# Attention phase: layout and storage of the low-part key operand, placement of the sample score buffer, and the event that hands the shared buffer to the gates

A Trainium2 kernel in Tile, reviewed for correctness before it was run.

## The reference

~~~python
import math
import jax, jax.numpy as jnp
from jax import lax
import numpy as np
D_MODEL = 1024
BATCH = 1
SEQ = 512
DEPTH = 1
DEC_BATCH = 1
DEC_SEQ = 32
PAST_LEN = 512
CHUNK = 64
Q_BLOCK = 128
DA_HEADS = 8
DA_HD = 64
DA_V = 2 * DA_HD
LRU_W = D_MODEL
LRU_BLOCKS = 8
LRU_BW = LRU_W // LRU_BLOCKS
CONV_W = 4
LRU_C = 8.0
XA_HEADS = 4
XA_HD = 256
N_MEM = 256
N_BUCKETS = 32
MAX_DISTANCE = 128
D_FF = ((8 * D_MODEL + 3 * 256 - 1) // (3 * 256)) * 256
N_BRANCH = 3
EPS = 1e-6
DA_QK_W = DA_HEADS * 2 * DA_HD
DA_V_W = DA_HEADS * DA_V
XA_W = XA_HEADS * XA_HD
IN_SPLITS = (DA_QK_W, 2 * DA_QK_W, 2 * DA_QK_W + DA_V_W, 2 * DA_QK_W + DA_V_W + LRU_W, 2 * DA_QK_W + DA_V_W + 2 * LRU_W)
IN_W = 2 * DA_QK_W + DA_V_W + 2 * LRU_W + XA_W
kernel_name = "hybrid_diffattn_rglru_streaming_step"
def rms_norm(x, g):
    x32 = x.astype(jnp.float32)
    y = x32 * lax.rsqrt(jnp.mean(x32 * x32, axis=-1, keepdims=True) + EPS)
    return (y * g.astype(jnp.float32)).astype(x.dtype)
def rel_bucket(rel):
    half = N_BUCKETS // 2
    max_exact = half // 2
    n = jnp.abs(rel)
    nf = jnp.maximum(n, 1).astype(jnp.float32)
    large = max_exact + (jnp.log(nf / max_exact) / math.log(MAX_DISTANCE / max_exact) * (half - max_exact)).astype(jnp.int32)
    large = jnp.minimum(large, half - 1)
    return jnp.where(rel > 0, half, 0) + jnp.where(n < max_exact, n, large)
def rel_bias(q_pos, k_pos, rel_table):
    b = rel_bucket(k_pos[None, :] - q_pos[:, None])
    return jnp.moveaxis(rel_table[b], -1, 0).astype(jnp.float32)
def diff_attention(q, k, v, q_pos, k_pos, rel_table, lam, subln_g, lambda_init):
    logits = jnp.einsum("bqhcd,bkhcd->bhcqk", q, k).astype(jnp.float32) * (DA_HD ** -0.5)
    logits = logits + rel_bias(q_pos, k_pos, rel_table)[None, :, None]
    visible = (k_pos[None, :] // CHUNK) <= (q_pos[:, None] // CHUNK)
    logits = jnp.where(visible, logits, -1e30)
    p = jax.nn.softmax(logits, axis=-1)
    w = p[:, :, 0] - lam * p[:, :, 1]
    out = jnp.einsum("bhqk,bkhe->bqhe", w.astype(v.dtype), v)
    return rms_norm(out, subln_g) * (1.0 - lambda_init)
def blocked_queries(attend, q, q_pos):
    B, S = q.shape[:2]
    nb = S // Q_BLOCK
    qb = jnp.moveaxis(q.reshape((B, nb, Q_BLOCK) + q.shape[2:]), 1, 0)
    pb = q_pos.reshape(nb, Q_BLOCK)
    out = lax.map(lambda a: attend(a[0], a[1]), (qb, pb))
    return jnp.moveaxis(out, 0, 1).reshape((B, S) + out.shape[3:])
def lru_combine(left, right):
    a_l, b_l = left
    a_r, b_r = right
    return a_l * a_r, a_r * b_l + b_r
def rglru_branch(xb, gb, conv_state, h0, conv_w, conv_b, w_rg_a, b_rg_a, w_rg_x, b_rg_x, rg_lambda):
    B, S, _ = xb.shape
    xpad = jnp.concatenate([conv_state.astype(xb.dtype), xb], axis=1)
    xc = conv_b + sum(xpad[:, j:j + S] * conv_w[j] for j in range(CONV_W))
    new_conv = xpad[:, -(CONV_W - 1):]
    xh = xc.reshape(B, S, LRU_BLOCKS, LRU_BW)
    r = jax.nn.sigmoid((jnp.einsum("bsni,nij->bsnj", xh, w_rg_a).reshape(B, S, LRU_W) + b_rg_a).astype(jnp.float32))
    i = jax.nn.sigmoid((jnp.einsum("bsni,nij->bsnj", xh, w_rg_x).reshape(B, S, LRU_W) + b_rg_x).astype(jnp.float32))
    log_a = -LRU_C * r * jax.nn.softplus(-rg_lambda.astype(jnp.float32))
    a = jnp.exp(log_a)
    mult = jnp.sqrt(-jnp.expm1(2.0 * log_a))
    u = mult * (i * xc.astype(jnp.float32))
    u = u.at[:, 0].add(a[:, 0] * h0.astype(jnp.float32))
    _, h = lax.associative_scan(lru_combine, (a, u), axis=1)
    out = h.astype(xb.dtype) * jax.nn.gelu(gb)
    return out, new_conv, h[:, -1]
def memory_kv(mem, g, w_mem_kv):
    B, M, _ = mem.shape
    kv = (rms_norm(mem, g) @ w_mem_kv).reshape(B, M, 2, XA_HEADS, XA_HD)
    return kv[:, :, 0], kv[:, :, 1]
def cross_attention(q, mem_k, mem_v):
    logits = jnp.einsum("bqhd,bmhd->bhqm", q, mem_k).astype(jnp.float32) * (XA_HD ** -0.5)
    p = jax.nn.softmax(logits, axis=-1)
    return jnp.einsum("bhqm,bmhd->bqhd", p.astype(mem_v.dtype), mem_v)
def layer_forward(x, pos, past_k, past_v, past_pos, conv_state, h0, mem_k, mem_v, rel_table, lp, lambda_init):
    B, S, _ = x.shape
    h = rms_norm(x, lp["norm_mix"])
    q, k, v, xb, gb, qc = jnp.split(h @ lp["w_in"], IN_SPLITS, axis=-1)
    q = q.reshape(B, S, DA_HEADS, 2, DA_HD)
    k = k.reshape(B, S, DA_HEADS, 2, DA_HD)
    v = v.reshape(B, S, DA_HEADS, DA_V)
    if past_k is None:
        k_all, v_all, k_pos = k, v, pos
    else:
        k_all = jnp.concatenate([past_k.astype(k.dtype), k], axis=1)
        v_all = jnp.concatenate([past_v.astype(v.dtype), v], axis=1)
        k_pos = jnp.concatenate([past_pos, pos])
    lam = (jnp.exp(jnp.sum(lp["lambda_q1"] * lp["lambda_k1"]).astype(jnp.float32))
           - jnp.exp(jnp.sum(lp["lambda_q2"] * lp["lambda_k2"]).astype(jnp.float32)) + lambda_init)
    def attend(qq, pp):
        return diff_attention(qq, k_all, v_all, pp, k_pos, rel_table, lam, lp["subln_g"], lambda_init)
    if S > Q_BLOCK:
        a_out = blocked_queries(attend, q, pos)
    else:
        a_out = attend(q, pos)
    if conv_state is None:
        conv_state = jnp.zeros((B, CONV_W - 1, LRU_W), xb.dtype)
        h0 = jnp.zeros((B, LRU_W), jnp.float32)
    b_out, new_conv, h_last = rglru_branch(xb, gb, conv_state, h0, lp["conv_w"], lp["conv_b"], lp["w_rg_a"],
                                           lp["b_rg_a"], lp["w_rg_x"], lp["b_rg_x"], lp["rg_lambda"])
    c_out = cross_attention(qc.reshape(B, S, XA_HEADS, XA_HD), mem_k.astype(x.dtype), mem_v.astype(x.dtype))
    ya = a_out.reshape(B, S, DA_V_W) @ lp["w_proj_a"]
    yb = b_out @ lp["w_proj_b"]
    yc = c_out.reshape(B, S, XA_W) @ lp["w_proj_c"]
    gates = jax.nn.sigmoid((h @ lp["w_gate"] + lp["b_gate"]).astype(jnp.float32)).astype(x.dtype)
    gates = gates.reshape(B, S, N_BRANCH, D_MODEL)
    merged = gates[:, :, 0] * ya + gates[:, :, 1] * yb + gates[:, :, 2] * yc
    x = x + merged @ lp["w_out"]
    h2 = rms_norm(x, lp["norm_ffn"])
    g_ff, u_ff = jnp.split(h2 @ lp["w_ffn_in"], 2, axis=-1)
    x = x + (jax.nn.silu(g_ff) * u_ff) @ lp["w_ffn_out"]
    return x, k, v, new_conv, h_last
def setup_inputs(seed: int = 0) -> dict:
    key = jax.random.key(seed)
    ks = jax.random.split(key, 40)
    f32 = jnp.float32
    nrm = lambda i, shape, s: jax.random.normal(ks[i], shape, f32) * s
    gain = lambda i, shape: 1.0 + 0.05 * jax.random.normal(ks[i], shape, f32)
    u = jax.random.uniform(ks[39], (DEPTH, LRU_W), f32, 0.9, 0.999)
    s = u ** (1.0 / LRU_C)
    return {
        "x_prompt": nrm(0, (BATCH, SEQ, D_MODEL), 1.0),
        "x_sample": nrm(1, (DEC_BATCH, DEC_SEQ, D_MODEL), 1.0),
        "mem_prompt": nrm(2, (BATCH, N_MEM, D_MODEL), 1.0),
        "cache_k": nrm(3, (DEPTH, DEC_BATCH, PAST_LEN, DA_HEADS, 2, DA_HD), 1.0),
        "cache_v": nrm(4, (DEPTH, DEC_BATCH, PAST_LEN, DA_HEADS, DA_V), 1.0),
        "state_conv": nrm(5, (DEPTH, DEC_BATCH, CONV_W - 1, LRU_W), 1.0),
        "state_lru": nrm(6, (DEPTH, DEC_BATCH, LRU_W), 0.5),
        "cache_mem_k": nrm(7, (DEPTH, DEC_BATCH, N_MEM, XA_HEADS, XA_HD), 1.0),
        "cache_mem_v": nrm(8, (DEPTH, DEC_BATCH, N_MEM, XA_HEADS, XA_HD), 1.0),
        "rel_table": nrm(9, (N_BUCKETS, DA_HEADS), 0.5),
        "norm_mix": gain(10, (DEPTH, D_MODEL)),
        "w_in": nrm(11, (DEPTH, D_MODEL, IN_W), D_MODEL ** -0.5),
        "lambda_q1": nrm(12, (DEPTH, DA_HD), 0.1),
        "lambda_k1": nrm(13, (DEPTH, DA_HD), 0.1),
        "lambda_q2": nrm(14, (DEPTH, DA_HD), 0.1),
        "lambda_k2": nrm(15, (DEPTH, DA_HD), 0.1),
        "subln_g": gain(16, (DEPTH, DA_V)),
        "conv_w": nrm(17, (DEPTH, CONV_W, LRU_W), CONV_W ** -0.5),
        "conv_b": nrm(18, (DEPTH, LRU_W), 0.01),
        "w_rg_a": nrm(19, (DEPTH, LRU_BLOCKS, LRU_BW, LRU_BW), LRU_BW ** -0.5),
        "b_rg_a": nrm(20, (DEPTH, LRU_W), 0.01),
        "w_rg_x": nrm(21, (DEPTH, LRU_BLOCKS, LRU_BW, LRU_BW), LRU_BW ** -0.5),
        "b_rg_x": nrm(22, (DEPTH, LRU_W), 0.01),
        "rg_lambda": jnp.log(s / (1.0 - s)),
        "norm_mem": gain(23, (DEPTH, D_MODEL)),
        "w_mem_kv": nrm(24, (DEPTH, D_MODEL, 2 * XA_W), D_MODEL ** -0.5),
        "w_proj_a": nrm(25, (DEPTH, DA_V_W, D_MODEL), DA_V_W ** -0.5),
        "w_proj_b": nrm(26, (DEPTH, LRU_W, D_MODEL), LRU_W ** -0.5),
        "w_proj_c": nrm(27, (DEPTH, XA_W, D_MODEL), XA_W ** -0.5),
        "w_gate": nrm(28, (DEPTH, D_MODEL, N_BRANCH * D_MODEL), D_MODEL ** -0.5),
        "b_gate": nrm(29, (DEPTH, N_BRANCH * D_MODEL), 0.01),
        "w_out": nrm(30, (DEPTH, D_MODEL, D_MODEL), D_MODEL ** -0.5),
        "norm_ffn": gain(31, (DEPTH, D_MODEL)),
        "w_ffn_in": nrm(32, (DEPTH, D_MODEL, 2 * D_FF), D_MODEL ** -0.5),
        "w_ffn_out": nrm(33, (DEPTH, D_FF, D_MODEL), D_FF ** -0.5),
        "norm_final": gain(34, (D_MODEL,)),
    }
def reference(x_prompt, x_sample, mem_prompt, cache_k, cache_v, state_conv, state_lru, cache_mem_k, cache_mem_v,
              rel_table, norm_mix, w_in, lambda_q1, lambda_k1, lambda_q2, lambda_k2, subln_g, conv_w, conv_b,
              w_rg_a, b_rg_a, w_rg_x, b_rg_x, rg_lambda, norm_mem, w_mem_kv, w_proj_a, w_proj_b, w_proj_c,
              w_gate, b_gate, w_out, norm_ffn, w_ffn_in, w_ffn_out, norm_final):
    past_len = cache_k.shape[2]
    pos_p = jnp.arange(x_prompt.shape[1], dtype=jnp.int32)
    past_pos = jnp.arange(past_len, dtype=jnp.int32)
    pos_s = past_len + jnp.arange(x_sample.shape[1], dtype=jnp.int32)
    xp, xs = x_prompt, x_sample
    kp_l, vp_l, cp_l, hp_l, mkp_l, mvp_l = [], [], [], [], [], []
    ks_l, vs_l, cs_l, hs_l = [], [], [], []
    for l in range(DEPTH):
        lambda_init = 0.8 - 0.6 * math.exp(-0.3 * l)
        lp = dict(norm_mix=norm_mix[l], w_in=w_in[l], lambda_q1=lambda_q1[l], lambda_k1=lambda_k1[l],
                  lambda_q2=lambda_q2[l], lambda_k2=lambda_k2[l], subln_g=subln_g[l], conv_w=conv_w[l],
                  conv_b=conv_b[l], w_rg_a=w_rg_a[l], b_rg_a=b_rg_a[l], w_rg_x=w_rg_x[l], b_rg_x=b_rg_x[l],
                  rg_lambda=rg_lambda[l], w_proj_a=w_proj_a[l], w_proj_b=w_proj_b[l], w_proj_c=w_proj_c[l],
                  w_gate=w_gate[l], b_gate=b_gate[l], w_out=w_out[l], norm_ffn=norm_ffn[l],
                  w_ffn_in=w_ffn_in[l], w_ffn_out=w_ffn_out[l])
        mk, mv = memory_kv(mem_prompt, norm_mem[l], w_mem_kv[l])
        xp, kp, vp, cp, hp = layer_forward(xp, pos_p, None, None, None, None, None, mk, mv, rel_table, lp, lambda_init)
        kp_l.append(kp); vp_l.append(vp); cp_l.append(cp); hp_l.append(hp); mkp_l.append(mk); mvp_l.append(mv)
        xs, ks_, vs_, cs_, hs_ = layer_forward(xs, pos_s, cache_k[l], cache_v[l], past_pos, state_conv[l],
                                               state_lru[l], cache_mem_k[l], cache_mem_v[l], rel_table, lp, lambda_init)
        ks_l.append(ks_); vs_l.append(vs_); cs_l.append(cs_); hs_l.append(hs_)
    y_prompt = rms_norm(xp, norm_final)
    y_sample = rms_norm(xs, norm_final)
    return (y_prompt, y_sample,
            jnp.stack(kp_l), jnp.stack(vp_l), jnp.stack(cp_l), jnp.stack(hp_l), jnp.stack(mkp_l), jnp.stack(mvp_l),
            jnp.stack(ks_l), jnp.stack(vs_l), jnp.stack(cs_l), jnp.stack(hs_l))
_drawn_inputs = setup_inputs
def setup_inputs(seed=0):
    import zlib
    import numpy as np
    out = dict(_drawn_inputs(seed))
    spreads = {}
    factors = {'lambda_q2': 200.0, 'b_rg_a': 24.986, 'b_rg_x': 8.0, 'b_gate': 30.167, 'lambda_q1': 2.773}
    for name, (base, spread) in spreads.items():
        noise = np.random.default_rng([zlib.crc32(name.encode()), seed]).standard_normal(out[name].shape)
        drawn = base * np.exp(spread * noise) if base else spread * noise
        out[name] = __import__('jax').numpy.asarray(drawn.astype(out[name].dtype))
    for name, factor in factors.items():
        out[name] = (out[name] * factor).astype(out[name].dtype)
    return out
~~~

## The kernel before

This version passed the check below.

Parts that the change does not touch are left out, as marked.

~~~python
import heapq
import math
from contextlib import ExitStack
import concourse.bass as bass
import concourse.tile as tile
from concourse import mybir
from concourse._compat import with_exitstack
F32 = mybir.dt.float32
F32R = mybir.dt.float32r
I32 = mybir.dt.int32
AF = mybir.ActivationFunctionType
OP = mybir.AluOpType
AX = mybir.AxisListType
PSUM = bass.MemoryType.PSUM
DRAM = bass.MemoryType.DRAM
P = 128
D = 1024
KD = D // P
TP = 512
TS = 32
T = TP + TS
HT = T // 2
NMEM = 256
DFF = 2816
HEADS = 8
PAST = 512
LC = 548
EPS = 1e-6
LAMBDA_INIT = 0.8 - 0.6 * math.exp(-0.3 * 0)
REL_LO = -(PAST + TS - 1)
REL_N = 127 - REL_LO + 1
BIG = 3.0e38
VEC_ROWS = [("conv_w", 32), ("conv_b", 8), ("b_rg_a", 8), ("b_rg_x", 8), ("rg_lambda", 8),
            ("norm_ffn", 8), ("b_gate", 24), ("state_lru", 8), ("state_conv", 24), ("norm_mem", 8),
            ("norm_mix", 8), ("norm_final", 8), ("subln_g", 1)]
VOFF = {}
# ... lines 37 to 40 left out
NVEC = _o
class Flow:
# ... lines 43 to 65 left out
    def dep(self, *aps):
        return max([self.now] + [self.when(a) for a in aps if hasattr(a, "tensor")])
    def charge(self, eng, cost, out, ins, port=False, lat=180.0):
        t = max(self.free[eng], self.free["port"] if port else 0.0, self.dep(*ins)) + cost
        self.free[eng] = t
# ... lines 71 to 104 left out
    def run(self, main):
        wait = None
        alive = True
        while alive or self.heap or self.blocked:
# ... lines 109 to 117 left out
            if alive and not callable(wait):
                t.append(wait)
            if not t:
                if not alive and not self.blocked:
# ... lines 122 to 155 left out
def hybrid_step(ctx: ExitStack, tc, io):
    nc = tc.nc
    op = lambda name, **kw: ctx.enter_context(tc.tile_pool(name=name, **kw))
# ... lines 159 to 170 left out
    S = {}
    def tl(pool, shape, dt, tag, bufs=1):
        return pool.tile(shape, dt, name=tag, tag=tag, bufs=bufs)
    def tu(pool, shape, dt, tag):
        uniq[0] += 1
        return pool.tile(shape, dt, name=f"{tag}{uniq[0]}", tag=f"{tag}{uniq[0]}", bufs=1)
    NB = {"acc": 2, "side": 4, "raw": 2, "wh": 3, "wl": 3, "t1": 4}
    for k_, n_ in NB.items():
        fl.bufs(k_, n_)
    def slot_tile(pool, shape, dt, tag):
        return pool.tile(shape, dt, name=tag, tag=tag, bufs=NB[tag])
# ... lines 182 to 219 left out
    def GT(out, a, b, o):
        nc.gpsimd.tensor_tensor(out, a, b, op=o)
        return fl.charge("G", 80 + 2.2 * nfree(out), out, (a, b), True)
    def LO(out, a, hi):
        return VT(out, a, f(hi), OP.subtract)
    def GS(out, a, s1, s2, o1, o2=None):
# ... lines 226 to 237 left out
    def dma(out, in_, nbytes):
# ... lines 239 to 243 left out
        return t + 2200
    def MM(out, lhsT, rhs, start, stop):
        nc.tensor.matmul(out, lhsT=lhsT, rhs=rhs, start=start, stop=stop)
        n = nfree(out)
# ... lines 248 to 269 left out
    LATE = [("gb", 0), ("gb", 1), "lru", ("qc", 0), ("yb", 0), ("gb", 2), ("qc", 1), ("yb", 1), ("gb", 3),
# ... lines 271 to 279 left out
    LAST, OTHERS = 3, 3
    FF_PARTS = [(0, 8), (8, 8), (16, 6)]
# ... lines 282 to 288 left out
    NQ = 2
# ... lines 290 to 402 left out
    ones_d = tl(const, [P, 1], F32, "ones_d")
    nc.vector.memset(onesm, 1.0 / P)
    nc.vector.memset(ones_d, 1.0 / D)
    vec = tl(const, [P, NVEC], F32, "vec")
    bgh = tl(const, [P, 24], F32, "bgh")
# ... lines 408 to 416 left out
    def rsqrt_(v, pool):
        shape = list(v.shape)
        y = tu(pool, shape, F32, "rsy")
        t = tu(pool, shape, F32, "rst")
        hv = tu(pool, shape, F32, "rsh")
        VS(y.bitcast(I32), v.bitcast(I32), -0.5, float(0x5f3759df), OP.mult, OP.add)
        VS(hv, v, -0.5, None, OP.mult)
# ... lines 424 to 441 left out
    def row_norm(pool, sqs, n, rb, ev, late=None):
        blocks = [(i, min(P, n - i * P)) for i in range((n + P - 1) // P)]
        full = n // P
        v = tu(pool, [P, len(blocks)], F32, "rs")
        if full < len(blocks):
            nc.vector.memset(v[:, full:], 1.0)
        banks = len(blocks) if len(sqs) > 1 else 1
        yield from fl.take(*["side"] * banks)
        pss = [side_tile() for _ in range(banks)]
        for a, sq in enumerate(sqs):
            if a:
                yield from fl.get(late)
            for i, r in blocks:
                MM(pss[i % banks][:r, i:i + 1], sq[:, i * P:i * P + r], ones_d, a == 0, a == len(sqs) - 1)
        yield fl.now + 100
        for i, r in blocks if banks > 1 else [(slice(0, full), P)] + blocks[full:]:
            ps = pss[i % banks if banks > 1 else 0]
            cols = i if isinstance(i, slice) else slice(i, i + 1)
            t = VS(v[:r, cols], ps[:r, cols], EPS, None, OP.add)
        for _ in pss:
# ... lines 462 to 468 left out
        for i, r in blocks:
            o = (i % 4) * P
            MM(pss[i // 4][:, o:o + r], y[:r, i:i + 1].to_broadcast([r, P]), ident[:r, :r], True, True)
        if rb is None:
            S[ev, "bank"] = pss[0]
# ... lines 474 to 481 left out
    def start_mem(sp):
# ... lines 483 to 486 left out
        for q in range(4):
            td.append(dma(memT[:, 2 * q:2 * q + 2], io["mem"][:, 2 * q:2 * q + 2], 262144))
            if q == 0:
                fl.set("mem dma 0")
# ... lines 491 to 501 left out
        for k in range(KD):
            yield from fl.take("msj")
            s_ = slot_tile(sp, [P, NMEM], F32, "msj")
            t = A(s_ if k else sq, memT[:, k], AF.Square)
            yield t
            if k:
                t = VT(sq, sq, s_, OP.add)
            fl.give("msj", t)
        yield t
# ... lines 511 to 513 left out
    def start_x(sp):
        xT = tl(sp, [P, KD, T], F32, "xT")
        td = []
        for q in range(4):
            yield from fl.get(("sent", 1 + q))
            td.append(dma(xT[:, 2 * q:2 * q + 2], io["x"][:, 2 * q:2 * q + 2], 557056))
            if q == 0:
                dma(ident, io["c_ident"], 65536)
        sq = tl(sp, [P, T], F32, "xsq")
        for k in range(KD):
            yield td[k // 2]
            yield from fl.take("xsj")
            s_ = slot_tile(sp, [P, T], F32, "xsj")
            t = A(s_ if k else sq, xT[:, k], AF.Square)
            yield t
            if k:
                t = VT(sq, sq, s_, OP.add)
            fl.give("xsj", t)
        yield t
        rbx = tl(sp, [P, T], F32, "rbx")
        yield from row_norm(sp, [sq], T, rbx, "rbx")
        def normalise(k):
            yield VX(xT[:, k], xT[:, k], vcol("norm_mix", k), rbx, OP.mult, OP.mult)
            yield A(hh[:, k], xT[:, k])
            fl.set(("h", k), LO(hl[:, k], xT[:, k], hh[:, k]))
        yield from fl.get("rbx")
        for k in range(KD):
            fl.spawn(member("start", normalise(k)), fl.now + 1500 * k)
    def start_vecs(sp):
# ... lines 543 to 554 left out
        for o in range(0, REL_N, 512):
            n = min(512, REL_N - o)
            p2 = side_tile()
            MM(p2[:HEADS, :n], rt, oh[:, o:o + n], True, True)
            pb.append((o, n, p2))
        yield fl.now + 100
        for o, n, p2 in pb:
# ... lines 562 to 570 left out
        VT(lp, lv[:, 0:4:2], lv[:, 1:4:2], OP.mult)
        nc.vector.tensor_reduce(ls, lp, AX.X, OP.add)
        yield fl.free["V"] + 400
        A(ls, ls, AF.Exp)
        VX(nlam, ls[:, 1:2], -LAMBDA_INIT, ls[:, 0:1], OP.add, OP.subtract)
        nc.vector.memset(sgn, 1.0)
        for m_ in (32, 96):
            VC(sgn[m_:m_ + 32], nlam[m_:m_ + 32])
# ... lines 579 to 600 left out
    def mem_evac(sp, c, j):
        def go(acc):
# ... lines 603 to 607 left out
            kf2 = S["mkf", c]
            if fl.ev.get("rbm", BIG) <= fl.now and fl.free["V"] < fl.now + 600:
                t = VT(kf2[:, j], acc[:, 0, :NMEM], S["rbm"], OP.mult)
                give_acc(t)
# ... lines 612 to 623 left out
    def mem_values(c):
# ... lines 625 to 629 left out
        for b in range(2):
            seq = [(a, k) for a in range(2) for k in range(KD)]
            for a, k in seq:
                yield from fl.get(("wvl" if a else "wvh", i, k * NQ // KD))
                for x in (memh, meml) if a == 0 else (memh,):
                    MM(acc[:, b, :256], x[k][:, b * P:(b + 1) * P], (wl if a else wh)[:, k],
                       x is memh and (a, k) == seq[0], (a, k) == seq[-1])
                yield None
        fl.give(("wv", i % 2))
        def go():
            yield from fl.get("rbm")
            cs = slice(c * 256, (c + 1) * 256)
            for b in range(2):
                t = A(S["mnat"][:, b, cs], acc[:, b, :256], scale=S["rbm", "rows"][:, b:b + 1])
            give_acc(t)
            yield t
            dma(mv_d[c], S["mnat"][:, :, cs], 262144)
        fl.spawn(member("start", go()), fl.now + 60)
    def main_mem(sp):
        for c in range(4):
            for j in range(2):
                yield from gemm([(c_mem[c], j, mem_evac(sp, c, j))], S["memh"], S["meml"], n=NMEM,
                                need=(lambda k: ("memx", k)) if c == j == 0 else None)
        for c in range(4):
            yield from fl.get(("wvh", c_mem[4 + c], 0))
            yield from mem_values(c)
    ah = al = None
    def mem_out():
        nonlocal ah, al
        ah = tl(actp, [P, KD, T], F32R, "ah")
        al = tl(actp, [P, KD, T], F32R, "al")
        fl.set("mem out")
        yield None
    def bias_ap(h, rel0, nq, nk):
        s = bvd[h]
        return bass.AP(tensor=s.tensor, offset=s.offset + rel0 - REL_LO, ap=[[REL_N - 1, nq], [1, nk]])
    def spread(hs):
        n = hs.stop - hs.start
        dma(bvd[hs].rearrange("h p n -> p h n"), bv1[None, hs].to_broadcast([P, n, REL_N]), n * P * REL_N * 8)
    def cs_(p):
        return slice(p * 256, (p + 1) * 256)
    MB = {"kcT": (0, 1024), "bs": (2048, T), "qpad": (2048 + 2 * T, 256)}
    def mb(tag, p):
        o, n = MB[tag]
        o += (p % 2) * n
        return S["mb"][:, o:o + n]
    def pair_setup(at, p):
        cs = cs_(p)
        hs = slice(2 * p, 2 * p + 2)
        yield from fl.take("qpad")
        S["qpad", p] = mb("qpad", p).rearrange("p (j q) -> p j q", j=2)
        nc.vector.memset(S["qpad", p], 0.0)
        fl.set(("qpad", p), fl.now + 300)
        yield from fl.get("bv")
        if p == 0:
            spread(hs)
        yield from fl.take("kcT", "bs")
        for j in range(2):
            h = 2 * p + j
            yield from fl.take("b4")
            b = slot_tile(at, [P, TP], F32, "b4")
            t = dma(b, bias_ap(h, -384, P, TP), 262144)
            S["b4", p, j] = b
            fl.set(("b4", p, j), t + 300)
            fl.spawn(member("attn", mask_tile(b, t)))
        kcT = mb("kcT", p).rearrange("p (j t) -> p j t", j=2)
        dma(kcT, io["cache_k"][hs].rearrange("h p t -> p h t"), 524288)
        bs = mb("bs", p)
        for j in range(2):
            for m_ in range(2):
                r = (2 * j + m_) * TS
                t = dma(bs[r:r + TS], bias_ap(2 * p + j, -PAST, TS, T), TS * T * 4)
        yield from fl.take("vc")
        vc = slot_tile(at, [P, 4, 256], F32, "vc")
        t = dma(vc, io["cache_v"][:, cs].rearrange("(t p) d -> p t d", p=P), 524288)
        S["kcT", p], S["bs", p], S["vc", p] = kcT, bs, vc
        fl.set(("setup", p), t)
        if p < 3:
            h2 = slice(2 * p + 2, 2 * p + 4)
            spread(h2)
    def mask_tile(b, t):
        yield t
        nc.vector.memset(b[0:64, TP - 64:], -8.0e30)
    def q_evac(at, p, j):
        def go(acc):
            yield from fl.get("at")
            yield from fl.take("qa")
            qa = slot_tile(S["at"], [P, 2, T], F32R, "qa")
            for m_ in range(2):
                r, o = slice(m_ * 64, m_ * 64 + 64), slice(64 - m_ * 64, 128 - m_ * 64)
                t = A(b2(qa[r, m_]), acc[r, :, :HT])
            yield t
            for m_ in range(2):
                r, o = slice(m_ * 64, m_ * 64 + 64), slice(64 - m_ * 64, 128 - m_ * 64)
                VT(b2(qa[o, m_]), acc[r, :, :HT], f(b2(qa[r, m_])), OP.subtract)
            yield from fl.get(("qpad", p))
            for m_ in range(2):
                r = slice(m_ * 64, m_ * 64 + 64)
                c0 = (2 * j + m_) * TS
                t = VC(S["qpad", p][r, j, c0:c0 + TS], acc[r, 1, HT - TS:HT])
            give_acc(t)
            S["q", p, j] = qa
            fl.set(("q", p, j), t)
        return lambda acc: member("attn", go(acc))
    def natural(src, dst, j):
        yield from fl.take("side", "side")
        ps, p2 = side_tile(), side_tile()
        for t in range(4):
            TR(ps[:, t * P:(t + 1) * P], src[:, t * P:(t + 1) * P])
        TR(p2[:TS, :P], src[:, TP:])
        yield fl.now + 100
        t1 = COPY(dst[:, 0:4, j * P:(j + 1) * P], ps.rearrange("p (t d) -> p t d", t=4))
        t2 = VC(dst[:TS, 4, j * P:(j + 1) * P], p2[:TS, :P])
        fl.give("side", t1)
        fl.give("side", t2)
        yield max(t1, t2)
    def k_evac(at, p, j):
        def go(acc):
            yield from fl.take("t1")
            kf = t1_tile()
            t = COPY(b2(kf), acc[:, :, :HT])
            give_acc(t)
            S["kf", p, j] = kf
            yield t
            dma(io["o_k"][2 * p + j], kf, 278528)
            yield from fl.take("ka", "kl")
            ka = slot_tile(at, [P, 2, TP], F32R, "ka")
            kl = slot_tile(at, [P, TP], F32R, "kl")
            for m_ in range(2):
                r, o = slice(m_ * 64, m_ * 64 + 64), slice(64 - m_ * 64, 128 - m_ * 64)
                t = VC(ka[r, m_], kf[r, :TP])
                VC(ka[o, m_], kf[r, :TP])
            S["k", p, j] = (ka, kl)
            yield t
            for m_ in range(2):
                r = slice(m_ * 64, m_ * 64 + 64)
                t = LO(kl[r], kf[r, :TP], ka[r, m_])
            fl.set(("k", p, j), t)
            for i in range(4):
                fl.spawn(member("attn", unit(at, p, j, i)))
        return lambda acc: member("attn", go(acc))
    def v_evac(at, p, j):
        def go(acc):
            yield from fl.take("t1")
            vf = t1_tile()
            t = COPY(b2(vf), acc[:, :, :HT])
            give_acc(t)
            if j == 0:
                yield from fl.take("vn")
                S["vn", p] = slot_tile(at, [P, 5, 256], F32, "vn")
            yield t
            yield from natural(vf, S["vn", p], j)
            fl.give("t1")
            fl.set(("v", p, j))
            if j == 1:
                yield from fl.get(("v", p, 0))
                cs = cs_(p)
                dma(io["o_vp"][:, cs].rearrange("(t p) d -> p t d", p=P), S["vn", p][:, 0:4], 524288)
                dma(io["o_vs"][:, cs], S["vn", p][:TS, 4], 32768)
                fl.spawn(member("attn", sample(at, p)))
        return lambda acc: member("attn", go(acc))
    def sample(at, p):
        yield from fl.get(("setup", p), ("q", p, 0), ("q", p, 1), ("k", p, 0), ("k", p, 1))
        yield from fl.take("es")
        yield from fl.take("acc")
        acc = slot_tile(accp, [P, 2, 512], F32, "acc")
        qpad, bs, vc, vn = S["qpad", p], S["bs", p], S["vc", p], S["vn", p]
        for j in range(2):
            MM(acc[:, 0, :], qpad[:, j], S["kcT", p][:, j], j == 0, j == 1)
        for j in range(2):
            MM(acc[:, 1, :TS], qpad[:, j], S["kf", p, j][:, TP:], j == 0, j == 1)
        for tg in ("qpad", "kcT", "t1", "t1"):
            fl.give(tg)
        es = slot_tile(at, [P, T], F32, "es")
        st = tu(at, [P, 4], F32, "sst")
        yield fl.now + 100
        Sf = acc.rearrange("p a b -> p (a b)")[:, :T]
        nc.vector.tensor_tensor_reduce(es, Sf, bs, -0.125, BIG, OP.add, OP.min, st[:, 0:1])
        t = fl.charge("V", 200 + T, es, (acc, bs))
        give_acc(t)
        fl.give("bs", t)
        if p == 3:
            fl.set("mb done", t)
        yield t + 100
        t = A(es, es, AF.Exp, scale=-1.0, bias=st[:, 0:1], accum_out=st[:, 1:2])
        yield t
        VR(st[:, 2:3], st[:, 1:2])
        VT(st[:, 2:3], st[:, 2:3], sgn, OP.mult)
        cm = slot_tile(at, [P, 64], F32, "cm")
        yield VS(cm, comb, st[:, 2:3], None, OP.mult)
        yield from fl.take("side")
        ps = side_tile()
        wts_ = slot_tile(at, [P, 5, 64], F32, "wts")
        for t in range(4):
            MM(ps[:, t * 64:(t + 1) * 64], es[:, t * P:(t + 1) * P], cm, True, True)
        MM(ps[:TS, 256:320], es[:, PAST:], cm, True, True)
        fl.give("es")
        yield fl.now + 100
        VC(wts_[:, 0:4], ps[:, :256].rearrange("p (t d) -> p t d", t=4))
        t = VC(wts_[:TS, 4], ps[:TS, 256:320])
        fl.give("side", t)
        yield t
        yield from fl.take("side")
        ps = side_tile()
        for j in range(2):
            for t in range(5):
                r = P if t < 4 else TS
                lw = vc[:, t, j * P:(j + 1) * P] if t < 4 else vn[:TS, 4, j * P:(j + 1) * P]
                MM(ps[:, j * TS:(j + 1) * TS], lw, wts_[:r, t, j * TS:(j + 1) * TS], t == 0, t == 4)
        fl.give("vc")
        yield fl.now + 100
        t = VC(S["oS"][:, 2 * p:2 * p + 2], ps[:, :2 * TS].rearrange("p (h q) -> p h q", h=2))
        fl.give("side", t)
        S["left", p] = S.get(("left", p), 9) - 1
        S["sampled"] = S.get("sampled", 0) + 1
        fl.spawn(member("attn", finalize(at, p)))
        if S["sampled"] == 4:
            fl.spawn(member("attn", sample_norm(at)), t)
    def stats_tiles(at, p):
        if ("st", p) not in S:
            S["st", p] = (tu(at, [P, 2, 2, 4], F32, "mn"), tu(at, [P, 2, 2, 4], F32, "sm"),
                          tu(at, [P, 8], F32, "ss"), tu(at, [P, 2, 4], F32, "cc"))
        return S["st", p]
    def unit(at, p, j, i):
        yield from fl.get(("q", p, j), ("k", p, j), ("b4", p, j), "vecs")
        mn, sm, ss, cc = stats_tiles(at, p)
        qa = S["q", p, j]
        ka, kl = S["k", p, j]
        b4 = S["b4", p, j]
        nk = (i + 1) * P
        N = max(nk, 256)
        yield from fl.take("e", "e", "side", "side")
        sl_, e = [], []
        for m_ in range(2):
            r = slice(m_ * 64, m_ * 64 + 64)
            s_ = side_tile()
            MM(s_[:, :N], qa[:, m_, i * P:(i + 1) * P], ka[:, m_, :N], True, False)
            MM(s_[:, :N], qa[r, m_, i * P:(i + 1) * P], kl[r, :N], False, True)
            sl_.append(s_)
            e.append(slot_tile(at, [P, TP], F32, "e"))
        yield fl.now + 100
        tt = []
        for m_ in range(2):
            nc.vector.tensor_tensor_reduce(e[m_][:, :nk], sl_[m_][:, :nk], b4[:, TP - nk:], -0.125, BIG,
                                           OP.add, OP.min, mn[:, j, m_, i:i + 1])
            t = fl.charge("V", 200 + nk, e[m_], (sl_[m_], b4))
            fl.give("side", t)
            tt.append(t + 100)
        for m_ in range(2):
            yield tt[m_]
            t = A(e[m_][:, :nk], e[m_][:, :nk], AF.Exp, scale=-1.0, bias=mn[:, j, m_, i:i + 1],
                  accum_out=sm[:, j, m_, i:i + 1])
        S["units", p, j] = S.get(("units", p, j), 0) + 1
        if S["units", p, j] == 4:
            for tg in ("qa", "ka", "kl"):
                fl.give(tg)
            fl.give("b4", t)
        yield t + 100
        c = cc[:, j, i:i + 1]
        VR(c, sm[:, j, 1, i:i + 1])
        VX(c, sm[:, j, 0, i:i + 1], nlam, c, OP.mult, OP.mult)
        t = VX(e[0][:, :nk], e[1][:, :nk], c, e[0][:, :nk], OP.mult, OP.add)
        fl.give("e", t)
        yield t
        yield from fl.take("wt", "side")
        ps = side_tile()
        wt = slot_tile(at, [P, TP], F32, "wt")
        for t in range(i + 1):
            TR(ps[:, t * P:(t + 1) * P], e[0][:, t * P:(t + 1) * P])
        fl.give("e")
        yield fl.now + 100
        t = COPY(wt[:, :nk], ps[:, :nk])
        fl.give("side", t)
        yield t
        yield from fl.get(("v", p, j))
        if ("on", p, j) not in S:
            yield from fl.take("on")
            if ("on", p, j) in S:
                fl.give("on")
            else:
                S["on", p, j] = slot_tile(at, [P, 4, P], F32, "on")
        on = S["on", p, j]
        yield from fl.take("side")
        o = side_tile()
        vn = S["vn", p]
        for t in range(i + 1):
            MM(o[:, :P], wt[:, t * P:(t + 1) * P], vn[:, t, j * P:(j + 1) * P], t == 0, t == i)
        fl.give("wt")
        yield fl.now + 100
        t = COPY(on[:, i], o[:, :P])
# ... lines 920 to 925 left out
    def finalize(at, p):
# ... lines 927 to 929 left out
        mn, sm, ss, cc = S["st", p]
        r0 = tu(at, [P, 8], F32, "r0")
        yield fl.when(ss)
        VR(r0.rearrange("p (j i) -> p j i", j=2), sm[:, :, 0, :])
# ... lines 934 to 939 left out
        for j in range(2):
# ... lines 941 to 949 left out
            yield fl.now + 100
            yield A(ah[:, h, :TP], ps, scale=subg)
            t = VX(al[:, h, :TP], ps, subg, f(ah[:, h, :TP]), OP.mult, OP.subtract)
            fl.give("side", t)
            fl.set(("ap", h), t)
    def sample_norm(at):
        oS = S["oS"]
        oSf = oS.rearrange("p h q -> p (h q)")
        sq = tu(at, [P, 256], F32, "osq")
        yield A(sq, oSf, AF.Square)
        yield from fl.take("side")
        ps = side_tile()
        MM(ps[:, :256], onesm, sq, True, True)
        yield fl.now + 100
        fl.give("side", VS(sq, ps[:, :256], EPS, None, OP.add))
        y = rsqrt_(sq, at)
        yield VT(oSf, oSf, y, OP.mult)
        yield from fl.get("mem out")
        yield A(ah[:, :, TP:], oS, scale=subg)
        t = VX(al[:, :, TP:], oS, subg, f(ah[:, :, TP:]), OP.mult, OP.subtract)
        fl.set("as", t)
    def main_pairs(at):
# ... lines 972 to 980 left out
    def gate_a(n):
        def go(acc):
            yield from fl.get("mb done")
            t = A(b2(m[:, n]), acc[:, :, :HT], AF.Tanh, scale=0.5, bias=bgh[:, n:n + 1])
            give_acc(t)
# ... lines 986 to 994 left out
    def lru_gates(lr, c):
# ... lines 996 to 1001 left out
        yield A(gh, graw)
        t = LO(gl, graw, gh)
        fl.give("graw", t)
        S["g", c] = (gh, gl)
# ... lines 1006 to 1008 left out
    def x_evac(lr, c, j):
        def go(acc):
# ... lines 1011 to 1034 left out
            yield A(xh, xc)
            yield LO(xl, xc, xh)
            yield from fl.get(("g", c))
            gh, gl = S["g", c]
# ... lines 1039 to 1041 left out
            for g, th in ((0, thr), (1, thi)):
                yield from fl.take("side", "side")
                pss = []
                for hf in range(2):
                    ps = side_tile()
                    s = slice(hf * H2, (hf + 1) * H2)
                    for i, (a, b) in enumerate(((gh, xh), (gh, xl), (gl, xh))):
                        MM(ps[:, :H2], a[:, g, j], b[:, s], i == 0, i == 2)
                    pss.append((ps, s))
                yield fl.now + 100
                for ps, s in pss:
# ... lines 1053 to 1095 left out
    def scan(lr, c):
# ... lines 1097 to 1103 left out
        for n in ns:
# ... lines 1105 to 1109 left out
            VC(u[:, 514:515], vcol("state_lru", n))
            nc.vector.tensor_tensor_scan(hs, aa, u, 0.0, OP.mult, OP.add)
            t = fl.charge("V", 760, hs, (aa, u))
            for _ in range(3):
# ... lines 1114 to 1116 left out
            g2 = S["gel", n]
            VX(g2[:, :TP], g2[:, :TP], 0.5, hs[:, :TP], OP.mult, OP.mult)
            t = VX(g2[:, TP:], g2[:, TP:], 0.5, hs[:, 515:547], OP.mult, OP.mult)
            fl.give("hs", t)
            yield t
            yield A(bh[:, n], g2)
            t = LO(bl[:, n], g2, bh[:, n])
            fl.give("g2", t)
            fl.set(("b", n), t)
# ... lines 1126 to 1134 left out
    ch = cl = None
    def soft_rows(s_, e, free_side):
        st = tu(S["cr"], [P, 3], F32, "cst")[:s_.shape[0]]
        nc.vector.tensor_reduce(st[:, 0:1], s_, AX.X, OP.max)
        fl.charge("V", 200 + nfree(s_), st, (s_,))
        yield VS(st[:, 0:1], st[:, 0:1], -0.0625, None, OP.mult)
        t = A(e, s_, AF.Exp, scale=0.0625, bias=st[:, 0:1], accum_out=st[:, 1:2])
        if free_side:
            fl.give("side", t)
# ... lines 1144 to 1146 left out
    def cross_kv(cr, h):
        yield from fl.take("mraw", "mraw", "mh", "mh", "ml", "ml")
        res = []
        for src in (mk_d, mv_d):
            r = slot_tile(cr, [P, 2, 256], F32, "mraw")
            t = dma(r, src[h], 262144)
            res.append((r, t))
        outs = (io["o_mk"][h], io["o_mv"].rearrange("(t p) d -> p t d", p=P)[:, :, h * 256:(h + 1) * 256])
        for i, (r, t) in enumerate(res):
# ... lines 1156 to 1178 left out
    def cross(cr, h):
# ... lines 1180 to 1202 left out
        for qp in range(2):
# ... lines 1204 to 1221 left out
            for j in range(2):
                n = 0
                for t in range(2):
                    for a, b in ((mvh, pth), (mvh, ptl), (mvl, pth)):
                        MM(po[:, j * 256:(j + 1) * 256], a[:, t, j * P:(j + 1) * P], b[:, t], n == 0, n == 5)
                        n += 1
            fl.give("pth")
# ... lines 1229 to 1233 left out
            pov = po.rearrange("p (j q) -> p j q", j=2)
            d = (slice(None), slice(2 * h, 2 * h + 2), slice(qp * 256, qp * 256 + 256))
            yield A(ch[d], pov)
            t = VT(cl[d], pov, f(ch[d]), OP.subtract)
            fl.give("side", t)
            fl.set(("c", h, qp), t)
    def cross_sample(cr, h):
# ... lines 1241 to 1249 left out
        for j in range(2):
            MM(sx, S["qsm"][:, 2 * h + j], ckT[:, j], j == 0, j == 1)
        fl.give("ck")
        e = slot_tile(cr, [P, NMEM], F32, "ce")[:TS]
        yield fl.now + 100
        yield from soft_rows(sx, e, True)
        yield from fl.take("side")
        ps = side_tile()
        for t in range(2):
            TR(ps[:, t * TS:(t + 1) * TS], e[:, t * P:(t + 1) * P])
        fl.give("ce")
        pts = tu(cr, [P, 2, TS], F32, "pts")
        yield fl.now + 100
        t = VC(pts, ps[:, :2 * TS].rearrange("p (t q) -> p t q", t=2))
# ... lines 1264 to 1267 left out
        for j in range(2):
            for t in range(2):
                MM(po[:, j * TS:(j + 1) * TS], cmv[:, t, j * P:(j + 1) * P], pts[:, t], t == 0, t == 1)
        fl.give("cv")
        yield fl.now + 100
        pov = po[:, :2 * TS].rearrange("p (n q) -> p n q", n=2)
        d = (slice(None), slice(2 * h, 2 * h + 2), slice(TP, T))
        yield A(ch[d], pov)
        t = VT(cl[d], pov, f(ch[d]), OP.subtract)
# ... lines 1277 to 1326 left out
    def square_sum(sq, n):
# ... lines 1328 to 1330 left out
        yield from fl.take("t1")
        s_ = t1_tile()
        yield A(s_, x2[:, n], AF.Square)
        t = VT(sq, sq, s_, OP.add)
        fl.give("t1", t)
        yield t
# ... lines 1337 to 1366 left out
    def ff_up(i, n):
        def go(acc):
# ... lines 1369 to 1378 left out
            yield A(fh[:, n], u)
            t = LO(flo[:, n], u, fh[:, n])
            fl.give("t1", t)
            fl.set(("f", i, n), t)
# ... lines 1383 to 1400 left out
    def last_evac(fp, n, half, acc):
        t0, m_ = half
        ts = slice(t0, t0 + m_)
        t = VT(x2[:, n, ts], acc, x2[:, n, ts], OP.add)
        give_acc(t)
# ... lines 1406 to 1408 left out
        if n < KD - 1:
            yield from fl.take("t1")
            s_ = t1_tile()[:, :m_]
            yield A(s_, x2[:, n, ts], AF.Square)
            t = VT(sq[0][:, ts], sq[0][:, ts], s_, OP.add)
            fl.give("t1", t)
            if n == KD - 2:
# ... lines 1416 to 1440 left out
    def ffn_out(fp, i):
# ... lines 1442 to 1450 left out
        for t0, m_ in ((0, 256), (256, T - 256)):
            for c, j, n in tiles[KD - split:]:
# ... lines 1453 to 1455 left out
                for q, (a, k) in enumerate([(a, k) for a in range(2) for k in range(nf)]):
                    if a == 1 and k == 0:
                        yield from fl.get(("wl", c, j))
                    for x in (fh, flo) if a == 0 else (fh,):
                        MM(acc, wts[c, j][a][:, k], x[:, k, t0:t0 + m_], q == 0 and x is fh,
                           q == 2 * nf - 1)
                    yield None
                fl.spawn(last_evac(fp, n, (t0, m_), acc), fl.now + 60)
    def idle(group):
        return lambda: active[group] == 0
    def main():
        nonlocal m, bh, bl, ch, cl, mh, ml, xgh, xgl, x2
        with tc.tile_pool(name="start", bufs=1) as sp:
            declare(mkf=3, xsj=2, msj=2)
            S["warm"] = tl(sp, [P, 8], F32, "warm")
            S["memh"] = [tl(sp, [P, NMEM], F32R, f"memh{k}") for k in range(KD)]
            S["meml"] = [tl(sp, [P, NMEM], F32R, f"meml{k}") for k in range(KD)]
            for q, (pool, tag) in enumerate(((mp, "m"), (actp, "al"))):
                S["wv", q] = tl(pool, [P, 2, KD, 256], F32R, tag)
                fl.bufs(("wv", q), 1)
            S["mnat"] = tl(actp, [P, 2, D], F32, "ah")
            fl.spawn(member("start", start_mem(sp)))
            yield from fl.get("mem dma 0")
            fl.spawn(load_weights())
            fl.spawn(split_weights(), fl.now + 1.0)
            fl.spawn(member("start", start_x(sp)), fl.now + 2.0)
            fl.spawn(member("start", start_vecs(sp)), fl.now + 3.0)
            yield fl.now + 4.0
            ws = side_tile()
            for _ in range(12):
                MM(ws[:, :P], onesm, onesm, True, True)
            yield from main_mem(sp)
            yield from gemm([(c_qkv[0][0], 0, q_evac(None, 0, 0))], hh, hl, need=lambda k: ("h", k))
            yield idle("start")
        with tc.tile_pool(name="attn", bufs=1, reuse_waits="tile") as at:
            declare(kcT=2, vc=1, bs=2, b4=3, qpad=2, qa=2, ka=2, kl=2, vn=2, es=1, cm=1,
                    wts=1, e=4, wt=2, on=2, ajunk=1)
            S["oS"] = tl(at, [P, HEADS, TS], F32, "oS")
            S["mb"] = tl(mp, [P, KD * T], F32, "m")
            S["at"] = at
            fl.spawn(softplus(), fl.now + 20000)
            fl.spawn(member("attn", pair_setup(at, 0)))
            fl.set("at")
            fl.spawn(mem_out(), fl.now + 12000)
            yield from main_pairs(at)
            m = tl(mp, [P, KD, T], F32, "m")
            for c in range(4):
                yield from gemm([(c_ga[c], j, gate_a(2 * c + j)) for j in range(2)], hh, hl)
            yield idle("attn")
        yield from fl.get("as", *[("ap", h) for h in range(8)])
        actb = op("actb", bufs=1, reuse_waits="tile")
        S["actb"] = actb
        with tc.tile_pool(name="lru", bufs=1, reuse_waits="tile") as lr:
            declare(L=10, g2=2, hs=1, gh=1, gl=1, graw=1)
            bh = tl(actb, [P, KD, T], F32R, "bh")
            bl = tl(actb, [P, KD, T], F32R, "bl")
            S["outs"] = tl(lr, [P, 8, KD], F32, "outs")
            yield from main_lru(lr)
            late = iter(LATE)
            yield from main_late(late, None)
            yield idle("lru")
        with tc.tile_pool(name="cross", bufs=1, reuse_waits="tile") as cr:
            S["cr"] = cr
            declare(mraw=2, mh=2, ml=2, cq=4, ce=4, pth=1, ptl=1, ck=1, cv=1)
            S["qsm"] = tl(cr, [P, 8, TS], F32, "qsm")
            ch = tl(actp, [P, KD, T], F32R, "ah")
            cl = tl(actp, [P, KD, T], F32R, "al")
            yield from main_late(late, cr)
            yield idle("cross")
        fp = op("ffn", bufs=1, reuse_waits="tile")
        x2 = tl(fp, [P, KD, T], F32, "x2")
        S["sq"] = (tl(fp, [P, T], F32, "sqa"), tl(fp, [P, T], F32, "sqb"))
        mh = tl(actb, [P, KD, T], F32R, "bh")
        ml = tl(actb, [P, KD, T], F32R, "bl")
# ... lines 1530 to 1544 left out
OUTS = [("o_y", (P, KD, T)), ("o_k", (HEADS, P, T)), ("o_vp", (TP, D)), ("o_vs", (TS, D)),
        ("o_st", (P, 8, KD)), ("o_mk", (4, P, 2, NMEM)), ("o_mv", (NMEM, D))]
def host_arrays(inputs):
# ... lines 1548 to 1551 left out
    def tiles(w):
        k, n = w.shape[-2:]
        return w.reshape(k // P, P, n // 256, 256).transpose(2, 1, 0, 3)
    a = {"x": cols(np.concatenate([i["x_prompt"].reshape(TP, D), i["x_sample"].reshape(TS, D)], 0)),
         "mem": cols(i["mem_prompt"]),
         "cache_k": i["cache_k"].reshape(PAST, HEADS, P).transpose(1, 2, 0),
# ... lines 1558 to 1578 left out
def host_outputs(r):
# ... lines 1580 to 1583 left out
    y = r["o_y"].transpose(2, 1, 0).reshape(T, D)
    out = (y[:TP].reshape(1, TP, D), y[TP:].reshape(1, TS, D),
           k[:TP].reshape(1, 1, TP, HEADS, 2, 64), r["o_vp"].reshape(1, 1, TP, HEADS, P),
           st[0:3].reshape(1, 1, 3, D), st[3].reshape(1, 1, D), mk, r["o_mv"].reshape(1, 1, NMEM, 4, 256),
           k[TP:].reshape(1, 1, TS, HEADS, 2, 64), r["o_vs"].reshape(1, 1, TS, HEADS, P),
           st[4:7].reshape(1, 1, 3, D), st[7].reshape(1, 1, D))
    return tuple(np.ascontiguousarray(o) for o in out)
def build(nc, arrays, tile_mod):
    io = {}
    for k, a in arrays.items():
        io[k] = nc.dram_tensor("in_" + k, a.shape, mybir.dt.from_np(a.dtype), kind="ExternalInput").ap()
    for k, shape in OUTS:
        io[k] = nc.dram_tensor(k, shape, F32, kind="ExternalOutput").ap()
    with tile_mod.TileContext(nc) as tc:
        hybrid_step(tc, io)
def kernel(**inputs):
# ... lines 1600 to 1602 left out
    arrays = host_arrays(inputs)
    nc = _bacc.Bacc("TRN2", target_bir_lowering=False, num_devices=1)
    build(nc, arrays, _tile)
    r = _run(nc, [{"in_" + k: a for k, a in arrays.items()}], core_ids=[0])
    return host_outputs(r.results[0])
~~~

## The change

The correction matmul of each prompt score tile should use all 128 contraction rows and the same stationary slice of `qa` as the matmul before it, not a 64-row slice. The low part of k therefore moves into two persistent `[P, 2, TP]` tiles. Their unused halves are zeroed once, and a free list hands the tiles out. To pay for the larger tiles, the sample score buffer `es` moves into the spare tail of the shared `mb` tile, and "mb done" is now announced after the last read of `es`.

~~~diff
--- before.py
+++ after.py
@@ -667,9 +667,9 @@
         n = hs.stop - hs.start
         dma(bvd[hs].rearrange("h p n -> p h n"), bv1[None, hs].to_broadcast([P, n, REL_N]), n * P * REL_N * 8)
     def cs_(p):
         return slice(p * 256, (p + 1) * 256)
-    MB = {"kcT": (0, 1024), "bs": (2048, T), "qpad": (2048 + 2 * T, 256)}
+    MB = {"kcT": (0, 1024), "bs": (2048, T), "qpad": (2048 + 2 * T, 256), "es": (2560 + 2 * T, T)}
     def mb(tag, p):
         o, n = MB[tag]
         o += (p % 2) * n
         return S["mb"][:, o:o + n]
@@ -753,18 +753,20 @@
             yield t
             dma(io["o_k"][2 * p + j], kf, 278528)
             yield from fl.take("ka", "kl")
             ka = slot_tile(at, [P, 2, TP], F32R, "ka")
-            kl = slot_tile(at, [P, TP], F32R, "kl")
+            i_kl = S["kl free"].pop(0)
+            kl = S["kl", i_kl]
             for m_ in range(2):
                 r, o = slice(m_ * 64, m_ * 64 + 64), slice(64 - m_ * 64, 128 - m_ * 64)
                 t = VC(ka[r, m_], kf[r, :TP])
                 VC(ka[o, m_], kf[r, :TP])
             S["k", p, j] = (ka, kl)
+            S["i_kl", p, j] = i_kl
             yield t
             for m_ in range(2):
                 r = slice(m_ * 64, m_ * 64 + 64)
-                t = LO(kl[r], kf[r, :TP], ka[r, m_])
+                t = LO(kl[r, m_], kf[r, :TP], ka[r, m_])
             fl.set(("k", p, j), t)
             for i in range(4):
                 fl.spawn(member("attn", unit(at, p, j, i)))
         return lambda acc: member("attn", go(acc))
@@ -799,18 +801,16 @@
         for j in range(2):
             MM(acc[:, 1, :TS], qpad[:, j], S["kf", p, j][:, TP:], j == 0, j == 1)
         for tg in ("qpad", "kcT", "t1", "t1"):
             fl.give(tg)
-        es = slot_tile(at, [P, T], F32, "es")
+        es = mb("es", 0)
         st = tu(at, [P, 4], F32, "sst")
         yield fl.now + 100
         Sf = acc.rearrange("p a b -> p (a b)")[:, :T]
         nc.vector.tensor_tensor_reduce(es, Sf, bs, -0.125, BIG, OP.add, OP.min, st[:, 0:1])
         t = fl.charge("V", 200 + T, es, (acc, bs))
         give_acc(t)
         fl.give("bs", t)
-        if p == 3:
-            fl.set("mb done", t)
         yield t + 100
         t = A(es, es, AF.Exp, scale=-1.0, bias=st[:, 0:1], accum_out=st[:, 1:2])
         yield t
         VR(st[:, 2:3], st[:, 1:2])
@@ -823,8 +823,10 @@
         for t in range(4):
             MM(ps[:, t * 64:(t + 1) * 64], es[:, t * P:(t + 1) * P], cm, True, True)
         MM(ps[:TS, 256:320], es[:, PAST:], cm, True, True)
         fl.give("es")
+        if p == 3:
+            fl.set("mb done")
         yield fl.now + 100
         VC(wts_[:, 0:4], ps[:, :256].rearrange("p (t d) -> p t d", t=4))
         t = VC(wts_[:TS, 4], ps[:TS, 256:320])
         fl.give("side", t)
@@ -860,12 +862,11 @@
         N = max(nk, 256)
         yield from fl.take("e", "e", "side", "side")
         sl_, e = [], []
         for m_ in range(2):
-            r = slice(m_ * 64, m_ * 64 + 64)
             s_ = side_tile()
             MM(s_[:, :N], qa[:, m_, i * P:(i + 1) * P], ka[:, m_, :N], True, False)
-            MM(s_[:, :N], qa[r, m_, i * P:(i + 1) * P], kl[r, :N], False, True)
+            MM(s_[:, :N], qa[:, m_, i * P:(i + 1) * P], kl[:, m_, :N], False, True)
             sl_.append(s_)
             e.append(slot_tile(at, [P, TP], F32, "e"))
         yield fl.now + 100
         tt = []
@@ -882,8 +883,9 @@
         S["units", p, j] = S.get(("units", p, j), 0) + 1
         if S["units", p, j] == 4:
             for tg in ("qa", "ka", "kl"):
                 fl.give(tg)
+            S["kl free"].append(S["i_kl", p, j])
             fl.give("b4", t)
         yield t + 100
         c = cc[:, j, i:i + 1]
         VR(c, sm[:, j, 1, i:i + 1])
@@ -1492,8 +1494,13 @@
                     wts=1, e=4, wt=2, on=2, ajunk=1)
             S["oS"] = tl(at, [P, HEADS, TS], F32, "oS")
             S["mb"] = tl(mp, [P, KD * T], F32, "m")
             S["at"] = at
+            S["kl free"] = [0, 1]
+            for q in S["kl free"]:
+                S["kl", q] = tu(at, [P, 2, TP], F32R, "klz")
+                for m_ in range(2):
+                    nc.vector.memset(f(S["kl", q][64 - m_ * 64:128 - m_ * 64, m_]), 0.0)
             fl.spawn(softplus(), fl.now + 20000)
             fl.spawn(member("attn", pair_setup(at, 0)))
             fl.set("at")
             fl.spawn(mem_out(), fl.now + 12000)
~~~

## The check

The check is the build for the chip, then a run in the instruction-level simulator with its race detector on. The run must end, and the outputs must be finite and agree with the reference within bounds. The ways it can end:

A. it passes
B. a data race: two accesses to the same memory (SBUF, PSUM or DRAM) that nothing orders, a PSUM bank conflict among them
C. a semaphore race: a wait that different increments can meet, or an increment or clear that is not ordered with a wait and can change what the wait sees
D. deadlock or hang: instructions wait on each other for ever, whether the build finds the cycle, the simulator stops, or the run times out
E. NaN or inf turns up in an output or on the way
F. wrong values: finite, but they differ from the reference by more than the check allows
G. a read of memory that was never written or still holds another tile's data, or an access out of bounds
H. the build refuses the kernel: no space, an operand or instruction that the hardware rules do not allow, or a check of the builder such as low-precision accumulation
I. the chip stops the program with an error

## The review, before the run

**Algebra of the wider matmul.** `qa[r, m_]` holds the high part of q, and `qa[o, m_]` holds its low part. The first matmul with `ka` sums hi·hi and lo·hi. The second now also multiplies the `o` rows of `qa` by `kl[o, m_]`, which must be zero.
- The memset covers rows `64 - m_*64:128 - m_*64`: rows 64–127 for m_=0 and rows 0–63 for m_=1. That is exactly `o`.
- `LO(kl[r, m_], kf[r, :TP], ka[r, m_])` writes only `r`, so the zeros survive every reuse.
- Together the two writes cover all 128 rows and 512 columns before any read. The `qa` rows are finite and fully written before `("q", p, j)` is set, so 0·finite stays 0.

**kl reuse.** `fl.take("ka", "kl")` still counts two, and `S["kl free"]` starts as `[0, 1]`.
- The pop follows the take. The append follows the give in the same generator step, so the list is not empty when a take has been granted.
- The give happens at `S["units", p, j] == 4`, after all four units have emitted their `kl` matmuls.
- Over 8 (p, j) trips each index is rewritten only after its readers are in the trace. Tile orders the WAR between PE and the Vector engine.

**es inside mb.** T=544 and the tile has 8·544 = 4352 columns.
- kcT occupies 0–2048, bs 2048–3136, qpad 3136–3648, and es starts at 2560+1088 = 3648 and ends at 4192. Nothing overlaps and the end is inside the tile.
- `mb("es", 0)` always uses the same slot. `fl.take("es")` with one slot serialises the four samples, and the give still follows the last `es` matmul.

**Handing mb to m.** `gate_a` writes the new `m` tile, same tag with one slot, only after `fl.get("mb done")`.
- The old place for the event, after the reduce, would now be too early, because Exp and five matmuls still use `es`. The new `fl.set("mb done")` follows `MM(ps[:TS, 256:320], es[:, PAST:], cm, True, True)`, the last access to the shared tile for p=3.
- Earlier samples have given `es` by then, so they no longer touch mb. The release of the old tile covers every accessor, and because `gate_a` waits for the event, the first write of `m` stands after them in the code.

**Deadlock.** Gate evacuations may hold both `acc` slots while they wait for "mb done". Sample 3 takes its `acc` before the reduce, as before, and returns it there. The added stretch needs Exp, `cm` and one "side" bank, never `acc`. The visible "side" holders in this phase release without needing `acc`. Whether sample 3 gets its `acc` ahead of the second gate gemm is an older question that this change barely moves.

**PSUM.** The pair still uses start True then False and stop False then True on the same bank, so the group is intact. N is at most 512 columns of fp32, one bank.

**Engine rules.** `LO` reads `kf[r]` and `ka[r, m_]` from the same start partition. The reduce into `es` has one PSUM and one SBUF input. The memsets start at partitions 0 and 64.

**Space.** kl grows from 2·2048 to 2·4096 bytes per partition, and es gives back 2176. The net is +1920 bytes per partition in the attention pool. The omitted allocations prevent an exact total, but a rough count puts the phase near the limit, and moving es looks sized for this.

**Least trust.** `nc.vector.memset(f(S["kl", q][...]), 0.0)` writes an F32R matmul operand through an fp32 view, whereas the other F32R operands in the visible code are written as F32R. A builder rule on the producer's dtype would refuse it. The value 0 needs no rounding, and nothing shown states such a rule. Together with the 1920 extra bytes, this makes a build refusal the main alternative.

Chances: A 0.73, B 0.02, C 0.01, D 0.05, E 0.01, F 0.03, G 0.03, H 0.11, I 0.01.

Forecast: A

## The result

The version passed the check. It also gave the right result on a Trainium2 chip.

## Which parts matter

Each of these was run through the same check:

- the change without its part at lines 757 to 763 (from `kl = slot_tile(at, [P, TP], F32R, "kl")`) of the kernel before: was refused by the build ("AssertionError: tensor_tensor free size mismatch: AP[0] has 1 elements per partition, AP[1] has 512 elements per partition /   line 438, in wrapped: yield from gen /   line 766, in go: t = LO(kl[r, m_], kf[r, :TP], ka[r, m_])")

## Why

The build accepted the kernel, the simulator with its race detector ended clean, and a Trainium2 chip gave the right result. The reasons below come from the code. One run with a part left out bears on one of them.

**The wider correction matmul.** The new second matmul contracts all 128 rows: `MM(s_[:, :N], qa[:, m_, i * P:(i + 1) * P], kl[:, m_, :N], False, True)`. `qa` holds the high part of q in rows `r` and the low part in rows `o`. The result equals that of the old 64-row matmul if `kl[o, m_]` is zero and the `qa` rows are finite.
- The memset on `S["kl", q][64 - m_ * 64:128 - m_ * 64, m_]` covers exactly `o`: rows 64–127 for `m_` = 0 and rows 0–63 for `m_` = 1.
- `LO(kl[r, m_], ...)` writes only `r`, so the zeros last through every reuse.
- This depends on the two tiles being persistent. A fresh `slot_tile` of the new shape with no memset would leave the `o` rows unwritten, and the matmul would read them (not run).

**Shape and index moved together.** The run with the allocation part left out decides this point. With `kl` still `[P, TP]`, `kl[r, m_]` names one column, and the build stopped at `LO` with 1 element against 512. It shows that the new indexing needs the new tile. It does not test the zeros or the free list.

**Reuse of the two tiles.** `fl.take("ka", "kl")` still admits two holders, and the free list starts as `[0, 1]`. An index returns only when `S["units", p, j] == 4`, after all four units have issued their `kl` matmuls. The next `LO` into that tile is therefore later in the code, and Tile orders it behind those reads as a write after read on one tile. Returning the index after the first unit could let new values be written ahead of matmuls still to be issued (not run).

**`es` inside `mb`.** With T = 544, kcT takes columns 0–2048, bs 2048–3136, qpad 3136–3648 and es 3648–4192, out of 4352. A second `es` slot would end at 4736, past the tile. The code always uses slot 0, and the count `es=1` lets one sample hold it at a time.

**Handing the buffer to `m`.** `m` shares tag "m" with `mb`, and that tag has one slot. `gate_a` first writes `m` after `fl.get("mb done")`. The event now follows `MM(ps[:TS, 256:320], es[:, PAST:], cm, True, True)`, the last access of pair 3 to `mb`.
- Pair 2 is finished with `mb` by then. `("setup", 3)` is set after `fl.take("vc")` with `vc=1`, and each sample gives "vc" after its last `es` matmul. This supposes that the setups take "vc" in pair order.
- Had the event stayed after the reduce, the first write of `m` could stand in the code before the Exp and the matmuls on `es`. The new tile needs the old one released, and the release depends on those later accesses. How that would end was not run.

**Space and builder rules.** The `kl` tiles add 4096 bytes per partition and `es` returns 2176, a net of 1920. The build found room, and it accepted the zero memset through the fp32 view of an F32R tile.

**Not settled.** No run shows whether the phase would still fit with `es` left in its own pool, or how much room remains.

## On a chip

A simulator pass does not by itself show that the chip multiplies the F32R high and low parts as precisely as the split assumes. For this version the chip run gave the right result. This rests on the F32R dtypes in the code and on that run; nothing shown states the chip's F32R precision.

## The review in hindsight

The forecast was right. The deciding steps were matching the memset rows to `o` ("That is exactly `o`"), adding up the `mb` columns to 4192 of 4352, and placing "mb done" after the last `es` matmul. The place given least trust, the memset through an fp32 view, was accepted by the build, and so were the 1920 extra bytes.

One step was thinner than it read: "Earlier samples have given `es` by then". A count of one keeps the samples apart, but does not say that sample 3 comes last. What ties it down, if the setups take "vc" in pair order, is `fl.take("vc")` with `vc=1` before `fl.set(("setup", p), t)`, together with the give of "vc" after the `es` matmuls in `sample`. The review did not cite it.

The claim that the free list is not empty when a take has been granted also assumes that `fl.give` does not resume a waiter before the append that follows it. The body of `give` is left out, and the passing run agrees with the assumption.

## What to carry to other kernels

When a matmul is widened to rows that earlier were left out, check that the added rows of one operand are zero, that those of the other are written and finite, that the zeros are written before the first read, and that no later write touches them. When a buffer moves into a shared tile, add up the offsets against the tile's size, and move the event that frees the tile past the new last reader. When a tile's shape changes, check every index into it: here the build refused the new index on the old shape.
